# A change to a kernel

A Trainium2 kernel in Tile. Each change is traced through the code before it is run; then its result is given, and at the end why.

## The inputs

From the reference program:

~~~python
D_MODEL = 1024
BATCH = 1
SEQ = 256
DEPTH = 1
DEC_BATCH = 1
DEC_SEQ = 2048
PAST_LEN = 128
EPS = 1e-6
POOL_WINDOWS = (2, 4, 8, 16)
POOL_GROUPS = len(POOL_WINDOWS)
POOL_WIDTH = D_MODEL
POOL_GDIM = POOL_WIDTH // POOL_GROUPS
FOUR_GROUPS = 4
FOUR_WIDTH = D_MODEL // 2
FOUR_GDIM = FOUR_WIDTH // FOUR_GROUPS
ATTN_HEADS = 4
ATTN_WIDTH = D_MODEL // 2
HEAD_DIM = ATTN_WIDTH // ATTN_HEADS
N_MEM = 256
N_BRANCH = 3
IN_SPLITS = (POOL_WIDTH, POOL_WIDTH, FOUR_WIDTH, FOUR_WIDTH, ATTN_WIDTH, ATTN_WIDTH, N_BRANCH * D_MODEL)
IN_WIDTH = sum(IN_SPLITS)
kernel_name = "gated_pool_fourier_memxattn_encoder"
_drawn_inputs = setup_inputs
def setup_inputs(seed: int = 0) -> dict:
    key = jax.random.key(seed)
    ks = jax.random.split(key, 20)
    f32 = jnp.float32
    nrm = lambda k, shp, s: jax.random.normal(k, shp, f32) * s
    return {
        'x_prompt': nrm(ks[0], (BATCH, SEQ, D_MODEL), 1.0),
        'x_sample': nrm(ks[1], (DEC_BATCH, DEC_SEQ, D_MODEL), 1.0),
        'mem_prompt': nrm(ks[2], (BATCH, N_MEM, D_MODEL), 1.0),
        'mem_sample': nrm(ks[3], (DEC_BATCH, N_MEM, D_MODEL), 1.0),
        'norm_in': 1.0 + nrm(ks[4], (DEPTH, D_MODEL), 0.05),
        'norm_mem': 1.0 + nrm(ks[5], (DEPTH, D_MODEL), 0.05),
        'w_in': nrm(ks[6], (DEPTH, D_MODEL, IN_WIDTH), D_MODEL ** -0.5),
        'w_pool_grp': nrm(ks[7], (DEPTH, POOL_GROUPS, POOL_GDIM, POOL_GDIM), POOL_GDIM ** -0.5),
        'pool_scale': 1.0 + nrm(ks[8], (DEPTH, POOL_WIDTH), 0.05),
        'w_four_grp': nrm(ks[9], (DEPTH, FOUR_GROUPS, FOUR_GDIM, FOUR_GDIM), FOUR_GDIM ** -0.5),
        'w_kv': nrm(ks[10], (DEPTH, D_MODEL, 2 * ATTN_WIDTH), D_MODEL ** -0.5),
        'w_pool_out': nrm(ks[11], (DEPTH, POOL_WIDTH, D_MODEL), POOL_WIDTH ** -0.5),
        'w_four_out': nrm(ks[12], (DEPTH, FOUR_WIDTH, D_MODEL), FOUR_WIDTH ** -0.5),
        'w_attn_out': nrm(ks[13], (DEPTH, ATTN_WIDTH, D_MODEL), ATTN_WIDTH ** -0.5),
        'b_gate': nrm(ks[14], (DEPTH, N_BRANCH * D_MODEL), 0.1),
        'w_o': nrm(ks[15], (DEPTH, D_MODEL, D_MODEL), D_MODEL ** -0.5),
        'norm_f': 1.0 + nrm(ks[16], (D_MODEL,), 0.05),
    }
def setup_inputs(seed=0):
    import zlib
    import numpy as np
    out = dict(_drawn_inputs(seed))
    spreads = {}
    factors = {'norm_mem': 8.0, 'pool_scale': 4.466, 'b_gate': 4.364}
    for name, (base, spread) in spreads.items():
        noise = np.random.default_rng([zlib.crc32(name.encode()), seed]).standard_normal(out[name].shape)
        drawn = base * np.exp(spread * noise) if base else spread * noise
        out[name] = __import__('jax').numpy.asarray(drawn.astype(out[name].dtype))
    for name, factor in factors.items():
        out[name] = (out[name] * factor).astype(out[name].dtype)
    return out
~~~

## The kernel

This version passes the check below. Parts that the changes do not touch are left out, as marked.

~~~python
import math
from contextlib import ExitStack
import numpy as np
import concourse.bass as bass
import concourse.tile as tile
from concourse import mybir
from concourse.masks import make_identity
from concourse._compat import with_exitstack
F32 = mybir.dt.float32
F32R = mybir.dt.float32r
AF = mybir.ActivationFunctionType
ALU = mybir.AluOpType
AX = mybir.AxisListType
P = 128
D = 1024
SP_, SS = 256, 2048
T = SP_ + SS
NB = 3
TB = T // NB
H = TB // 2
# ... lines 21 to 24 left out
PV0, PG0, FV0, FG0, Q0, AG0, MG0 = 0, 1024, 2048, 2560, 3072, 3584, 4096
@with_exitstack
def tile_hybrid_encoder(
    ctx: ExitStack,
    tc: tile.TileContext,
    x_prompt, x_sample, mem_prompt, mem_sample, norm_in, norm_mem, w_in, w_pool, pool_scale,
# ... lines 31 to 33 left out
):
    nc = tc.nc
    left = dict(side="left")
    right = dict(side="right")
    perm = tc.alloc_tile_pool(name="perm", bufs=1, **left)
    psum = tc.alloc_tile_pool(name="psum", bufs=4, space=bass.MemoryType.PSUM)
    dram = tc.alloc_tile_pool(name="dram", bufs=1, space=bass.MemoryType.DRAM)
# ... lines 41 to 46 left out
    def temp(name):
        return perm.tile([P, D], F32, tag="temp", name=name, bufs=7)
    def col(name, k=1):
        return perm.tile([P, 4], F32, tag="col", name=name, bufs=16)[:, :k]
    wp_d = dram.tile([D, D], F32, tag="wp", name="wp_d")
    xr_d = dram.tile([6, P, 2048], F32, tag="xr", name="xr_d")
    xq_d = dram.tile([9, P, 7, D], F32R, tag="xq", name="xq_d")
    q_d = dram.tile([4, P, 2, T], F32R, tag="qd", name="q_d")
    zb_d = dram.tile([4, P, 2, T], F32R, tag="zbd", name="zb_d")
    za_d = dram.tile([8, P, 2, T], F32R, tag="zad", name="za_d")
    ag_d = dram.tile([4, P, T], F32, tag="agd", name="ag_d")
# ... lines 58 to 60 left out
    ms_d = dram.tile([2, D, 512], F32R, tag="ms", name="ms_d")
    kv_d = dram.tile([2, 4, P, D], F32R, tag="kv", name="kv_d")
# ... lines 63 to 78 left out
    def split(hi, lo, src):
        nc.scalar.copy(hi, src)
        nc.vector.tensor_sub(lo, src, hi.bitcast(F32))
    class Stream:
# ... lines 83 to 86 left out
        def add(self, ap, width=D):
            self.src.append((ap, width))
            return len(self.src) - 1
        def load_upto(self, i):
            while self.loaded <= min(i, (self.limit or len(self.src)) - 1):
# ... lines 92 to 95 left out
                if len(ap.shape) == 3:
                    v = v.rearrange("p (a b) -> p a b", a=ap.shape[1])
# ... lines 98 to 100 left out
        def raw(self, i):
            self.load_upto(i)
            self.split_n = max(self.split_n, i + 1)
            return self.raws.pop(i)
        def split_upto(self, i):
            while self.split_n <= min(i, (self.limit or len(self.src)) - 1):
# ... lines 107 to 109 left out
                if k in self.alloc:
                    hl = self.alloc[k](k)
                else:
                    hl = hl_tile(f"hl{k}")
                t = self.raws.pop(k)
                split(hl[:, 0, :width], hl[:, 1, :width], t[:, :width])
                self.hls[k] = hl
                self.split_n += 1
                self.load_upto(k + 4)
        def get(self, i):
            self.split_upto(i + 2)
            return self.hls.pop(i)
    st = Stream()
    ring = {"extra": None, "raw": 0, "hl": 0}
    def raw_tile(name):
        ring["raw"] += 1
        if ring["extra"] and ring["raw"] % 5 == 0:
            return ring["extra"].tile([P, D], F32, tag="raw", name=name)
        return perm.tile([P, D], F32, tag="raw", name=name, bufs=4)
    def hl_tile(name):
        ring["hl"] += 1
        if ring["extra"] and ring["hl"] % 5 in (0, 3):
            return ring["extra"].tile([P, 2, D], F32R, tag="hl", name=name, bufs=2)
        return perm.tile([P, 2, D], F32R, tag="hl", name=name, bufs=3)
# ... lines 134 to 138 left out
    e_pv[0].append(st.add(w_in[0:P, PV0:PV0 + 512], 512))
    e_wp = [st.add(w_pool[0:512, :].rearrange("(a p) f -> p a f", p=P))]
    for d in range(1, 8):
        e_pv[0].append(st.add(w_in[d * P:(d + 1) * P, PV0:PV0 + 512], 512))
        if d >= 6:
            e_fv.append(st.add(ftile(w_in, FV0 + (d - 6) * P)))
    e_fv += [st.add(ftile(w_in, FV0 + g * P)) for g in (2, 3)]
    for ci in range(1, len(chunks)):
        for j in range(2):
            e_tok["x", ci, j] = st.add(x_rows(2 * chunks[ci] + j))
        if ci in MEM_AT:
            e_tok["m", ci, 0] = st.add(m_rows(MEM_AT[ci]))
    e_four = st.add(w_four.rearrange("(g p) f -> p g f", p=P), 512)
    e_wp.append(st.add(w_pool[512:1024, :].rearrange("(a p) f -> p a f", p=P)))
    for d in range(8):
        e_pv[1].append(st.add(w_in[d * P:(d + 1) * P, PV0 + 512:PV0 + D], 512))
    e_v = [st.add(w_kv[256 * i:256 * (i + 1), 512:1024].rearrange("(a p) f -> p a f", p=P)) for i in range(4)]
# ... lines 156 to 163 stand in the diff
                  for c in range(4)]
    e_pair = [[[st.add(ftile(w, c0)) for w, c0, _, _ in pr] for pr in pairs] for _ in range(NB)]
    n_pair = len(st.src)
    eb = []
    for b in range(NB):
        e = {"ya": []}
        e["yb"] = [st.add(ftile(w_four_out, c * P), 512) for c in range(8)]
        e["yc"] = [st.add(ftile(w_attn_out, c * P), 512) for c in range(8)]
        e["ya"] = [st.add(ftile(w_pool_out, c * P)) for c in range(8)]
        e["wo"] = [[st.add(w_o[d * P:(d + 1) * P, :]) for d in range(8)]
                   for _ in range(2)]
        eb.append(e)
    def rms_r(ss, k, nm):
        ms, sd, y, t, r = (col(f"{nm}_{q}", k) for q in ("ms", "sd", "y", "t", "r"))
        nc.vector.tensor_scalar(out=ms, in0=ss, scalar1=1.0 / D, scalar2=EPS, op0=ALU.mult, op1=ALU.add)
# ... lines 179 to 198 left out
    fvw = lf.tile([P, 4, 2, D], F32R, tag="fvw", name="fvw")
    lx = tc.alloc_tile_pool(name="lx", bufs=2, **left)
# ... lines 201 to 204 left out
    def bcast(name, src):
        t = temp(name)
        nc.scalar.dma_start(t, bass.AP(src.tensor, src.offset, [[0, P], [1, D]]))
        return t
    def fold_w(h):
        t = st.raw(e_wp[h])
        split(wpl_t[:, 0], wpl_t[:, 1], t.rearrange("p (a b) -> p a b", a=4))
        st.load_upto(e_wp[h] + 4)
    def fold_tr(h, d):
        i = e_pv[h][d]
        src = st.raw(i)
# ... lines 216 to 218 left out
        hl = hl_tile(f"pvT{h}_{d}")
        split(hl[:, 0, :512], hl[:, 1, :512], ps[:, 0, :])
        st.load_upto(i + 4)
        return hl
    def fold_mm(h, d, hl):
        ps = mm_tile(f"pfold{h}_{d}")
        for g in range(2):
            for k in range(2):
                i = 2 * g + k
                for s, (a, c) in enumerate(SPLITS):
                    nc.tensor.matmul(ps[:, 0, g * 256:(g + 1) * 256], lhsT=hl[:, a, i * P:(i + 1) * P],
                                     rhs=wpl_t[:, c, i, :], start=(k == 0 and s == 0), stop=(k == 1 and s == 2))
        out = temp(f"wfold{h}_{d}")
# ... lines 232 to 234 left out
    def prep(kind, ci, j, t=None):
# ... lines 236 to 239 left out
        nm = f"{kind}{ci}_{j}"
        ss = col(f"ss{nm}")
        xn = temp(f"xn{nm}")
        nc.scalar.activation(xn, t, AF.Square, accum_out=ss)
        r = rms_r(ss, 1, f"r{nm}")
# ... lines 245 to 249 left out
    def prep_all(ci):
        out = [prep("x", ci, 0), prep("x", ci, 1)]
        if ci in MEM_AT:
            out.append(prep("m", ci, 0))
        return out
    def transpose8(xn, nm):
        ps = mm_tile(f"pxt{nm}")
# ... lines 257 to 259 left out
    def spill(dst, a, t, c0, n):
        nc.gpsimd.dma_start(dst[a].rearrange("(d p) t -> p d t", p=P)[:, :, c0:c0 + n], t)
    V, G = nc.vector, nc.gpsimd
    def x_sums(x, ta, tb):
        x11, x21, x12, x22 = x
        V.tensor_sub(ta[:, 0], x12, x11)
        V.tensor_sub(ta[:, 1], x22, ta[:, 0])
        V.tensor_sub(tb[:, 0], x22, x12)
        V.tensor_sub(tb[:, 1], x21, ta[:, 1])
    def quarters(src):
        return [src[j][:, 4 * h:4 * h + 4, :].rearrange("p d t -> p (d t)") for j in range(2) for h in range(2)]
    def trans(ci, xn):
        c = chunks[ci]
        xc = lx.tile([P, 2, 2, 2, 512], F32R, tag="xc", name=f"xc{ci}")
        src = []
        for j in range(2):
            ps = transpose8(xn[j], f"{ci}_{j}")
            r = temp(f"xr{ci}_{j}")
            nc.scalar.copy(r, ps.rearrange("p d t -> p (d t)"))
            src.append(r.rearrange("p (d t) -> p d t", d=8))
            v = ps.rearrange("p (h d) t -> p h (d t)", h=2)
            split(xc[:, j, :, 0, :], xc[:, j, :, 1, :], v)
# ... lines 282 to 295 stand in the diff
        hl = hl_tile(f"mhl{ci}").rearrange("p a (d t) -> p a d t", d=8)
        split(hl[:, 0], hl[:, 1], transpose8(xn, f"m{ci}"))
        for a in range(2):
            spill(ms_d, a, hl[:, a], mt * P, P)
    def fv_mm(hl, ps, groups):
        for g in groups:
            o = flat(ps)[:, g * 256:(g + 1) * 256]
            for d in range(8):
                for s, (a, b) in enumerate(SPLITS):
                    nc.tensor.matmul(o, lhsT=fvw[:, g, a, d * P:(d + 1) * P], rhs=hl[:, :, d // 4, b, (d % 4) * P:(d % 4 + 1) * P],
# ... lines 306 to 324 left out
    hl = fold_tr(0, 0)
    fold_w(0)
    x0 = []
    for j in range(2):
        x0.append(temp(f"x0_{j}"))
# ... lines 330 to 332 left out
    def load_fvw(g):
        t = st.raw(e_fv[g])
        split(fvw[:, g, 0, :], fvw[:, g, 1, :], t)
        st.load_upto(e_fv[g] + 4)
    for d in range(8):
        nxt = fold_tr(0, d + 1) if d < 7 else None
        fold_mm(0, d, hl)
        hl = nxt
        if d in (1, 2):
            xn.append(prep("x", 0, d - 1, x0[d - 1]))
# ... lines 343 to 346 left out
    def make_csw(cs):
        t = st.raw(e_four)
        w4 = hl_tile("w4")
        split(w4[:, 0, :512], w4[:, 1, :512], t[:, :512])
        st.load_upto(e_four + 4)
        ps = mm_tile("pcsw")
        for q in range(2):
            for s, (a, c) in enumerate(SPLITS):
# ... lines 355 to 358 left out
    hl = trans(0, xn)
# ... lines 360 to 363 left out
    for ci in range(nchunk):
        ps = mm_tile(f"pfv{ci}")
        fv_mm(hl, ps, (0, 1))
# ... lines 367 to 375 left out
        fv_mm(hl, ps, (2, 3))
        fv_post(chunks[ci], ps)
        if ci == nchunk - 3:
            cs = perm.tile([P, 2, 2, P], F32R, tag="temp", name="cs", bufs=7)
# ... lines 380 to 383 left out
        if ci >= 1 and tabs:
            t, src = tabs.pop(0)
            nc.gpsimd.dma_start(t, src)
        hl = nhl
# ... lines 388 to 396 left out
    def leaf_odd(g):
        e, o = fe[:, g, :], fo[:, g, :]
        lo = lq.tile([P, D], F32, tag="hodd", name=f"hodd{g}", bufs=2)
# ... lines 400 to 402 left out
        (V if g == 0 else G).tensor_add(v[:, 1, :, ::-1], o[:, 1:513].rearrange("p (m q) -> p m q", q=2),
                                        o[:, 1023:511:-1].rearrange("p (m q) -> p m q", q=2))
        return lo
    def leaf_even(g):
# ... lines 407 to 413 left out
        le = lq.tile([P, D], F32, tag="heven", name=f"heven{g}", bufs=2)
# ... lines 415 to 417 left out
        V.tensor_add(v[:, 0], mq(E[:, 0:256]), mq(E[:, 512:256:-1]))
        V.tensor_sub(v[:, 1], mq(E[:, 0:256]), mq(E[:, 512:256:-1]))
        V.tensor_sub(v[:, 2], mq(E[:, 516:772]), mq(E[:, 1028:772:-1]))
        V.tensor_add(v[:, 3, :, ::-1], mq(E[:, 517:773]), mq(E[:, 1027:771:-1]))
# ... lines 422 to 430 left out
    def u_step(g, lv, sel, nm):
        ps = mm_tile(f"pu_{nm}{g}")
        n = len(sel)
        for i, q in enumerate(sel):
            nc.tensor.matmul(flat(ps)[:, i * P:(i + 1) * P], lhsT=lv[:, i * P:(i + 1) * P],
                             rhs=csw[:, q, g * P:(g + 1) * P], start=True, stop=True)
        src = flat(ps)[:, :n * P]
        if nm == "m":
            u = lq.tile([P, 384], F32, tag="um", name=f"um{g}", bufs=2)
            nc.scalar.copy(u, src)
        elif nm == "e":
            u = lq.tile([P, D], F32, tag="ue", name=f"ue{g}", bufs=2)
            nc.scalar.copy(u, src)
        else:
            u = hl_tile(f"u_{nm}{g}")
            split(u[:, 0, :], u[:, 1, :], src)
        return u
    def dft(o, terms):
        n = len(terms)
        for i, (u, k, t, j) in enumerate(terms):
            for s, (a, c) in enumerate(SPLITS):
                nc.tensor.matmul(o, lhsT=u[:, a, k * P:(k + 1) * P], rhs=t[:, j, c, :],
                                 start=(i == 0 and s == 0), stop=(i == n - 1 and s == 2))
    def dft_odd(g, u):
        ps = mm_tile(f"pdo{g}")
        for h, t in enumerate((podd, qodd)):
# ... lines 457 to 459 left out
    def comb_odd(g, ps):
        pc, f = temp(f"pco{g}"), temp(f"fo{g}")
        x = lq.tile([P, 2, 2, 257], F32, tag="x", name=f"xo{g}", bufs=2)
        pc3 = pc[:, :512].rearrange("p (h j) -> p h j", h=2)
        ps3 = ps[:, 1, :].rearrange("p (h j) -> p h j", h=2)
        nc.scalar.copy(pc[:, :512], ps[:, 0, :])
        V.tensor_add(x[:, 0, :, :256], pc3, ps3)
        V.tensor_sub(x[:, 1, :, :256], pc3, ps3)
        v = f.rearrange("p (s j) -> p s j", s=2)
        V.tensor_sub(v[:, :, 0:256], x[:, :, 0, :256], x[:, :, 1, :256])
        V.tensor_add(v[:, ::-1, 511:255:-1], x[:, :, 0, :256], x[:, :, 1, :256])
        nc.sync.dma_start(fo_d[g * P:(g + 1) * P, :], f)
    def dft_even(g, u, um):
        pe, po, pm = mm_tile(f"pee{g}"), mm_tile(f"peo{g}"), mm_tile(f"pem{g}")
        for q, ps in enumerate((pe, po)):
# ... lines 475 to 485 left out
    def comb_even(g, pe, po, pm):
        pc, f = temp(f"pce{g}"), temp(f"fe{g}")
        x = lq.tile([P, 2, 2, 257], F32, tag="x", name=f"xe{g}", bufs=2)
        pc3 = pc[:, :514].rearrange("p (h j) -> p h j", h=2)
        nc.scalar.copy(pc3, pe[:, :, :257])
        V.tensor_add(x[:, 0], pc3, po[:, :, :257])
        V.tensor_sub(x[:, 1], pc3, po[:, :, :257])
        v = f.rearrange("p (s i t) -> p s i t", s=2, t=2)
        V.tensor_sub(v[:, :, 0:128, 0], x[:, :, 0, 0:128], x[:, :, 1, 0:128])
        V.tensor_add(v[:, ::-1, 255:127:-1, 0], x[:, :, 0, 1:129], x[:, :, 1, 1:129])
        V.tensor_sub(v[:, :, 0:128, 1], x[:, :, 0, 129:257], x[:, :, 1, 129:257])
        V.tensor_add(v[:, ::-1, 255:127:-1, 1], x[:, :, 0, 129:257], x[:, :, 1, 129:257])
        nc.sync.dma_start(fe_d[g * P:(g + 1) * P, :], f)
        pr = temp(f"pcp{g}")
        nc.scalar.copy(pr[:, 0:128], pm[:, 0, :128])
        nc.scalar.copy(pr[:, 256:257], pm[:, 0, 128:129])
        V.tensor_sub(pr[:, 128:256], pr[:, 0:128], pm[:, 1, :128])
        V.tensor_add(pr[:, 383:256:-1], pr[:, 1:128], pm[:, 1, 1:128])
        nc.sync.dma_start(fp_d[g * P:(g + 1) * P, :], pr[:, 128:384])
    hl = fold_tr(1, 0)
    ho = he = hm = uo = None
    for d in range(8):
        nxt = fold_tr(1, d + 1) if d < 7 else None
        fold_mm(1, d, hl)
        hl = nxt
# ... lines 511 to 525 left out
            load_mn(mn_t[g], g)
        if g < 2:
            ho = leaf_odd(g + 2)
        pe = dft_even(g, ue, um)
        if g < 3:
            ue, um = u_step(g + 1, he, CSE, "e"), u_step(g + 1, hm, (0, 0, 1), "m")
        comb_even(g, *pe)
        if g < 2:
            he, hm = leaf_even(g + 2)
# ... lines 535 to 541 stand in the diff
        xop[o] = t
        fill_xop(b, o)
# ... lines 544 to 555 stand in the diff
    for i in range(4):
        w = st.get(e_v[i])
        for k in range(2):
            d = 2 * i + k
            for m in range(4):
                for s, (a, c) in enumerate(SPLITS):
# ... lines 562 to 568 stand in the diff
        for a in range(2):
            for m in range(2):
                nc.gpsimd.dma_start(
                    kv_d[r, :, :, 512 + a * 256 + m * P:512 + a * 256 + (m + 1) * P].rearrange("h p c -> p h c"),
                    hl[:, a, m * 512:(m + 1) * 512].rearrange("p (h c) -> p h c", h=4))
    for h in range(4):
        w = st.get(e_k[h])
        ps = mm_tile(f"pk{h}")
        for d in range(8):
            for s, (a, c) in enumerate(SPLITS):
                nc.tensor.matmul(ps[:, 0, :], lhsT=w[:, a, d * P:(d + 1) * P], rhs=mn(c, d),
                                 start=(d == 0 and s == 0), stop=(d == 7 and s == 2))
        kt = lmb.tile([P, 2, 512], F32R, tag="kt", name=f"kt{h}", bufs=2)
        split(kt[:, 0, :], kt[:, 1, :], ps[:, 0, :])
# ... lines 583 to 590 stand in the diff
    la = tc.alloc_tile_pool(name="la", bufs=1, reuse_waits="tile", **left)
    psg = tc.alloc_tile_pool(name="psg", bufs=1, space=bass.MemoryType.PSUM, reuse_waits="tile")
    def ld_tile(pool, name, bufs):
        return pool.tile([P, 800], F32, tag="ld", name=name, bufs=bufs)
    def half_tile(name):
        return la.tile([P, 2, 512], F32R, tag="half", name=name, bufs=2)
    for t in (ld_tile(la, "ld_", 2), half_tile("half_")):
        del t
    ring.update(extra=la, raw=0, hl=0)
# ... lines 600 to 607 stand in the diff
        if not halves:
            t = hl_tile(name).rearrange("p h (a f) -> p h a f", a=2)
            halves.extend((t[:, 0], t[:, 1]))
        return halves.pop(0)
    UW = 784
    def temp_half(name):
        return perm.tile([P, 2, 512], F32R, tag="temp", name=name, bufs=7)
    def z_store(dst, src, b, nm, tile_of=half_tile):
        for hf in range(2):
            t = tile_of(f"{nm}_{hf}")
# ... lines 618 to 623 stand in the diff
            nc.gpsimd.dma_start(t[:, 0:256], fp_d[rows, :])
            nc.gpsimd.dma_start(t[:, 256:512], fe_d[rows, 0:256])
            nc.gpsimd.dma_start(t[:, 512:768], fo_d[rows, 0:256])
        else:
            i0 = 256 + H * (b - 1)
            nc.gpsimd.dma_start(t[:, 0:H], fe_d[rows, i0:i0 + H])
            nc.gpsimd.dma_start(t[:, H:2 * H], fo_d[rows, i0:i0 + H])
    def gate_four(o, f, b):
        if b == 0:
            parts = ((slice(0, 256), slice(0, 256)), (slice(256, TB, 2), slice(256, 512)),
                     (slice(257, TB, 2), slice(512, 768)))
        else:
# ... lines 636 to 641 stand in the diff
            self.kinds = [pr[2:] for pr in pairs[i]]
            self.ps, self.ops, self.w = {}, {}, None
            self.out = None
        def raws(self):
            if self.w is None:
                i0, i1 = e_pair[self.b][self.i]
                r0, r1 = st.raw(i0), st.raw(i1)
                self.w = {"A11": r0[:, :512], "A12": r0[:, 512:], "A21": r1[:, :512], "A22": r1[:, 512:]}
            return self.w
        def prep(self, op):
            w = self.raws()
            if op == "S3":
                self.tb = temp(f"tb{self.nm}")
                w["S3"], w["S4"] = self.tb[:, :512], self.tb[:, 512:]
                V.tensor_sub(w["S3"], w["A11"], w["A21"])
            elif op == "S2":
                self.ta = temp(f"ta{self.nm}")
                w["S1"], w["S2"] = self.ta[:, :512], self.ta[:, 512:]
                V.tensor_add(w["S1"], w["A21"], w["A22"])
                V.tensor_sub(w["S2"], w["S1"], w["A11"])
            elif op == "S4":
                V.tensor_sub(w["S4"], w["A12"], w["S2"])
            t = w_half(f"w{op}_{self.nm}")
            split(t[:, 0, :], t[:, 1, :], w[op])
            self.ops[op] = t
            if op == "A22":
                st.load_upto(e_pair[self.b][self.i][1] + 5)
        def mm(self, p):
            tag, op, xo, first = PROD[p]
            if first:
                self.ps[tag] = psg.tile([P, 512], F32, tag=f"g{tag}", name=f"g{tag}_{self.nm}",
                                        bufs=2 if tag == "y" else 3)
            o = self.ps[tag][:, :384]
            w, x = self.ops.pop(op), xop[xo]
            for d in range(4):
                for s, (a, c) in enumerate(SPLITS):
# ... lines 678 to 680 left out
        def keep(self, nm):
            t = la.tile([P, 384], F32, tag="keep", name=f"{nm}_{self.nm}", bufs=5)
            nc.scalar.copy(t, self.ps["x"][:, :384])
            return t
        def act(self, k, out, src):
            _, _, kind, idx = pairs[self.i][k]
            if kind in FUNC:
                bias = vecT[:, idx:idx + 1] if kind == "g" else 0.0
                nc.scalar.activation(out, src, FUNC[kind], bias=bias)
            elif out is not src:
                nc.scalar.copy(out, src)
        def store(self, k):
# ... lines 693 to 702 stand in the diff
            def v(ap):
                return ap[:, :384].rearrange("p (c t) -> p c t", c=3)
            if self.out is None:
                self.out = [la.tile([P, 3, 2, P], F32, tag="out", name=f"out{k}_{self.nm}", bufs=4) for k in range(2)]
            o0, o1 = self.out
            if p == 1:
                if self.kinds[0][0] == "fg":
                    self.four = [ld_tile(la, f"four{k}_{self.nm}", 2) for k in range(2)]
                    for k in range(2):
                        load_four(self.four[k], self.kinds[k][1], self.b)
                self.s1 = self.keep("s1")
            elif p == 6:
                self.u2 = self.keep("u2")
            elif p == 5:
                u4 = self.keep("u4")
                V.tensor_add(o1[:, :, 1, :], v(u4), v(self.ps["z"]))
            elif p == 2:
                V.tensor_add(o0[:, :, 0, :], v(self.s1), v(self.ps["y"]))
            elif p == 3:
                self.act(0, o0[:, :, 1, :], v(self.ps["x"]))
                if pairs[self.i][0][2] in FUNC:
                    self.act(0, o0[:, :, 0, :], o0[:, :, 0, :])
                self.store(0)
            elif p == 4:
                V.tensor_add(o1[:, :, 0, :], v(self.u2), v(self.ps["z"]))
                if pairs[self.i][1][2] in FUNC:
# ... lines 729 to 746 stand in the diff
            nc.gpsimd.memset(U[:, 0:8], 0.0)
            nc.gpsimd.memset(U[:, 264:272], 0.0)
            nc.gpsimd.dma_start(U[:, 8:264], pv_d[c][:, 0:256])
            nc.gpsimd.dma_start(U[:, 272:792], pv_d[c][:, 256:776])
        else:
            n = min(T, TB * (b + 1) + HALO) - (TB * b - HALO)
            if n < UW:
# ... lines 754 to 780 stand in the diff
    seq = []
    for b in range(NB):
        pr = plist[b]
        seq += [(q, p) for p in ALONE for q in pr[:2]]
        for n in range(2, NP - 2):
            seq += [(pr[n + dn], p) for dn, p in ORDER if n + dn >= 2]
        tail = [(pr[NP - 3], 3), (pr[NP - 3], 4)]
        for p in ALONE:
            seq += [(q, p) for q in pr[NP - 2:]]
            if tail:
                seq.append(tail.pop(0))
    last_use = {}
# ... lines 793 to 817 stand in the diff
    psum = tc.alloc_tile_pool(name="psum2", bufs=4, space=bass.MemoryType.PSUM, reuse_waits="tile")
    ring["extra"] = None
    lb = tc.alloc_tile_pool(name="lb", bufs=1, reuse_waits="tile", **left)
    nf = lb.tile([P, D], F32, tag="nf", name="nf")
    lw = tc.alloc_tile_pool(name="lw", bufs=1, reuse_waits="tile", **left)
    rz = tc.alloc_tile_pool(name="rz", bufs=1, reuse_waits="tile", **right)
    st.limit = None
    def zt(k, name):
        return rz.tile([P, 2, TB], F32R, tag=f"z{k}", name=name, bufs=(4, 4, 5)[k])
    def load_z(k, name, src, b, eng=nc.gpsimd):
        t = zt(k, name)
        eng.dma_start(t.bitcast(F32), src[:, :, b * TB:(b + 1) * TB].bitcast(F32))
        return t
    def load_zb(b, eng=nc.gpsimd):
        return [load_z(0, f"zb{b}_{g}", zb_d[g], b, eng) for g in range(4)]
    def v2(ap):
        return ap.rearrange("p (a b) -> p a b", a=2)
    def z_split(z, src):
        split(z[:, 0, :], z[:, 1, :], src)
    def load_cols(src, name, b):
        t = ld_tile(lw, name, 5)
        nc.sync.dma_start(t[:, :TB], src[:, b * TB:(b + 1) * TB])
        return t
    ZC = ((0, H), (H, H))
    def proj(i, rhs, nd, nm):
        w = st.get(i)
        ps = mm_tile(nm)
        for d in range(nd):
            for s, (a, c) in enumerate(SPLITS):
                for j, (c0, n) in enumerate(ZC):
# ... lines 848 to 852 left out
    class Attention:
        def __init__(self, b):
            self.b = b
            self.k, self.v, self.q, self.sm, self.pT, self.zc = {}, {}, {}, {}, {}, {}
            self.sg = {}
# ... lines 858 to 861 left out
        def load(self, h):
            b = self.b
            for r in self.reqs():
                t = lw.tile([P, 2, 256], F32R, tag="k", name=f"k{b}_{h}_{r}", bufs=4)
                nc.gpsimd.dma_start(t, kv_d[r, h, :, 0:512].rearrange("p (a m) -> p a m", a=2))
                self.k[h, r] = t
        def load_v(self, h):
            b = self.b
            for r in self.reqs():
                t = lw.tile([P, 2, 2, P], F32R, tag="v", name=f"v{b}_{h}_{r}", bufs=4)
                nc.gpsimd.dma_start(t, kv_d[r, h, :, 512:1024].rearrange("p (a m c) -> p a m c", a=2, m=2))
                self.v[h, r] = t
        def load_q(self, h, eng=nc.gpsimd):
            self.q[h] = load_z(2, f"q{self.b}_{h}", q_d[h], self.b, eng)
        def scores(self, h):
            b, q = self.b, self.q.pop(h)
            for hf in range(2):
                ps = mm_tile(f"ps{b}_{h}_{hf}")
                for t in range(3):
                    tt = 3 * hf + t
                    for s, (a, c) in enumerate(SPLITS):
# ... lines 883 to 889 left out
                pe = temp(f"pe{b}_{h}_{hf}")
# ... lines 891 to 898 left out
        def turn(self, h):
            b = self.b
            for hf in range(2):
                ps = mm_tile(f"pt{b}_{h}_{hf}")
                pe = self.sm.pop((h, hf))
                for m in range(2):
                    for t in range(3):
                        nc.tensor.transpose(ps[:, m, t * P:(t + 1) * P],
                                            pe[:, t * 256 + m * P:t * 256 + (m + 1) * P], ident)
                z = zt(2, f"pT{b}_{h}_{hf}")
                split(v2(z[:, 0, :]), v2(z[:, 1, :]), ps[:, :, :H])
                self.pT[h, hf] = z
        def values(self, h):
            b = self.b
            sg = self.sg.pop(h)
            ps = mm_tile(f"po{b}_{h}")
            for hf in range(2):
                z = self.pT.pop((h, hf))
                segs = ((0, 256, 0), (256, 128, 1)) if (b == 0 and hf == 0) else ((0, H, 1),)
                for c0, n, r in segs:
                    for m in range(2):
                        for s, (a, c) in enumerate(SPLITS):
                            nc.tensor.matmul(ps[:, hf, c0:c0 + n], lhsT=self.v[h, r][:, a, m, :],
                                             rhs=z[:, c, m * H + c0:m * H + c0 + n],
                                             start=(m == 0 and s == 0), stop=(m == 1 and s == 2))
            nc.vector.tensor_mul(v2(sg[:, :TB]), v2(sg[:, :TB]), ps[:, :, :H])
# ... lines 925 to 941 stand in the diff
    at.load(0)
    at.load_q(0, nc.sync)
    nc.scalar.dma_start(nf, bass.AP(norm_f.tensor, norm_f.offset, [[0, P], [1, D]]))
    for b in range(NB):
        e = eb[b]
        last = b == NB - 1
        class Loads:
            def __init__(self, todo, ahead):
                self.todo, self.ahead, self.done = todo, ahead, []
            def get(self, i):
                while len(self.done) <= min(i + self.ahead, len(self.todo) - 1):
                    k = len(self.done)
                    self.done.append(self.todo[k](k))
                return self.done[i]
        def gates(k, ahead=3):
            return Loads([lambda c, k=k, b=b: load_cols(g_d[8 * k + c], f"g{k}_{b}_{c}", b) for c in range(8)], ahead)
        lg = gates(1, 2)
        if b == 0:
            lg.get(0)
            partial = None
        for c in range(8):
            sg = lg.get(c)
            ps = proj(e["yb"][c], y_rhs(zb), 4, f"pyb{b}_{c}")
# ... lines 965 to 972 stand in the diff
            nc.vector.tensor_add(partial[:, c, :], partial[:, c, :], sg[:, :TB])
        lg = gates(2)
        for c in range(8):
            za[c] = load_z(0 if c < 4 else 2, f"za{b}_{c}", za_d[c], b)
        for c in range(8):
            sg = lg.get(c)
            merge(c, sg, proj(e["yc"][c], y_rhs(at.zc), 4, f"pyc{b}_{c}"))
        m = {}
        lg = gates(0, 1)
        for c in range(8):
            sg = lg.get(c)
            merge(c, sg, proj(e["ya"][c], y_rhs(za), 8, f"pya{b}_{c}"))
            m[c] = zt(1 if c < 4 else 2, f"m{b}_{c}")
# ... lines 986 to 992 stand in the diff
            at.load(0)
            at.load_q(0)
        if last:
            lw.release()
            rw = tc.alloc_tile_pool(name="rw", bufs=1, reuse_waits="tile", **left)
            for i in e["wo"][0][2:]:
                st.alloc[i] = lambda k: rw.tile([P, 2, D], F32R, tag="wo", name=f"wo{k}", bufs=6)
        def load_x(t):
            x = temp(f"xr{t}")
# ... lines 1002 to 1010 left out
        def o_post(t, h, ps, eng):
            nc.vector.tensor_add(h, h, flat(ps))
            junk = temp(f"hq{t}")
# ... lines 1014 to 1019 left out
        for gr in range(2):
            tts = [6 * b + 3 * gr + t for t in range(3)]
            xt = [load_x(t) for t in tts]
            if last and gr == 1:
                for t, h in zip(tts[:2], xt):
# ... lines 1025 to 1028 left out
                t, h = tts[2], xt[2]
                junk = temp(f"hq{t}")
# ... lines 1031 to 1048 left out
            for d in range(8):
                w = st.get(e["wo"][gr][d])
                wres.append(w)
                for t in range(3):
                    o_mm(tts[t], ps[t], d, w)
            for t in range(3):
                o_post(tts[t], xt[t], ps[t], nc.gpsimd)
# ... lines 1056 to 1068 left out
def _table(fn, ns, ks, scale, width=None):
# ... lines 1070 to 1072 left out
    if width is not None and width > t.shape[1]:
        t = np.concatenate([t, np.zeros((t.shape[0], width - t.shape[1]))], 1)
    r = -t.shape[0] % P
    if r:
        t = np.concatenate([t, np.zeros((r, t.shape[1]))], 0)
    s = _split12(t).reshape(2, -1, P, t.shape[1])
# ... lines 1079 to 1128 left out
_SHAPES = {
    "x_prompt": (SP_, D), "x_sample": (SS, D), "mem_prompt": (256, D), "mem_sample": (256, D),
    "norm_in": (D,), "norm_mem": (D,), "w_in": (D, 7168), "w_pool_grp": (D, 256), "pool_scale": (D,),
    "w_four_grp": (512, P), "w_kv": (D, D), "w_pool_out": (D, D), "w_four_out": (512, D),
    "w_attn_out": (512, D), "b_gate": (3072,), "w_o": (D, D), "norm_f": (D,),
}
_CONSTS = ["t_cs", "t_podd", "t_qodd", "t_evn", "t_p44x", "t_pp", "t_pq", "t_edge"]
_OUTS = [(SP_, D), (SS, D)]
def kernel(**inputs):
    import concourse.bacc as _bacc
    from concourse.bass_utils import run_bass_kernel_spmd as _run
# ... lines 1140 to 1142 left out
    for name in list(_SHAPES) + _CONSTS:
# ... lines 1144 to 1146 left out
        args.append(nc.dram_tensor(f"in_{name}_dram", a.shape, mybir.dt.from_np(a.dtype), kind="ExternalInput").ap())
    for i, shape in enumerate(_OUTS):
        args.append(nc.dram_tensor(f"out_{i}_dram", shape, F32, kind="ExternalOutput").ap())
    with tile.TileContext(nc, schedule_with_timeline_sim=True) as tc:
        with tc.manual_schedule(engines={mybir.EngineType.Pool}):
# ... lines 1152 to 1154 left out
    return y[0].reshape(1, SP_, D), y[1].reshape(1, SS, D)
~~~

## The check

Each version is built for the chip and then run in the instruction-level simulator with its race detector on. The run must end, and the outputs must be finite and agree with the reference within bounds. A version can fail by a data race, a semaphore race, a deadlock, NaN or inf, wrong values, a read of memory that it has not written, or a refusal by the build. The simulator fills memory that was never written with NaN and refuses most reads of bytes that still belong to an earlier tile. Tile gives a tile its slot at its first write; tiles of one tag take their slots in the order in which the code first writes them, while other ready work may be reordered; a deadlock over slots is found when the kernel is built.

## Change 1, to the kernel above

~~~diff
--- before.py
+++ after.py
@@ -156,8 +156,8 @@
     e_k = [st.add(ftile(w_kv, h * P)) for h in range(4)]
     st.limit = len(st.src)
     pairs = [((wp_d, c * P, "pv", c), (wp_d, (c + 4) * P, "pv", c + 4)) for c in range(4)]
+    pairs += [((w_in, FG0 + g * P, "fg", g), (w_in, FG0 + (g + 2) * P, "fg", g + 2)) for g in range(2)]
     pairs += [((w_in, PG0 + c * P, "pg", c), (w_in, PG0 + (c + 4) * P, "pg", c + 4)) for c in range(4)]
-    pairs += [((w_in, FG0 + g * P, "fg", g), (w_in, FG0 + (g + 2) * P, "fg", g + 2)) for g in range(2)]
     pairs += [((w_in, Q0 + h * P, "q", h), (w_in, AG0 + h * P, "ag", h)) for h in range(4)]
     for k in (1, 2, 0):
         pairs += [((w_in, MG0 + 1024 * k + c * P, "g", 8 * k + c), (w_in, MG0 + 1024 * k + (c + 4) * P, "g", 8 * k + c + 4))
@@ -282,14 +282,14 @@
             if c >= 3:
                 nc.gpsimd.dma_start(xr_d[c - 3][:, j * D:(j + 1) * D], r)
         if c < 3:
-            nc.gpsimd.dma_start(xq_d[c][:, 0:2, :], xc[:, 0].rearrange("p h a f -> p h (a f)"))
-            nc.gpsimd.dma_start(xq_d[c][:, 2, :], xc[:, 1, 1].rearrange("p a f -> p (a f)"))
+            nc.gpsimd.dma_start(xq_d[c][:, 0:3:2, :], xc[:, 0].rearrange("p h a f -> p h (a f)"))
+            nc.gpsimd.dma_start(xq_d[c][:, 1, :], xc[:, 1, 1].rearrange("p a f -> p (a f)"))
             ts = [temp(f"xt{ci}_{k}").rearrange("p (o f) -> p o f", o=2) for k in range(2)]
             x_sums(quarters(src), *ts)
             for k in range(2):
                 hl = hl_tile(f"xth{ci}_{k}").rearrange("p o (a f) -> p o a f", a=2)
                 split(hl[:, :, 0, :], hl[:, :, 1, :], ts[k])
-                nc.gpsimd.dma_start(xq_d[c][:, 3 + 2 * k:5 + 2 * k, :], hl.rearrange("p o a f -> p o (a f)"))
+                nc.gpsimd.dma_start(xq_d[c][:, 3 + k:6 + k:2, :], hl.rearrange("p o a f -> p o (a f)"))
         return xc
     def trans_mem(ci, xn):
         mt = MEM_AT[ci]
@@ -535,7 +535,7 @@
     lq.release()
     rp.release()
     rx = tc.alloc_tile_pool(name="rx", bufs=1, reuse_waits="tile", **right)
-    XOPS = (0, 5, 4, 1, 3, 2, 6)
+    XOPS = (0, 4, 5, 2, 3, 1, 6)
     xop = {}
     def load_xop(b, o):
         t = rx.tile([P, 3, 2, 4, P], F32R, tag=f"xo{o}", name=f"xo{b}_{o}")
@@ -544,12 +544,15 @@
     def fill_xop(b, o):
         nc.gpsimd.dma_start(xop[o].rearrange("p c a d t -> p c (a d t)"),
                             xq_d[3 * b:3 * b + 3].rearrange("c p o f -> p c o f")[:, :, o, :])
-    for o in XOPS:
-        xop[o] = rx.tile([P, 3, 2, 4, P], F32R, tag=f"xo{o}", name=f"xo0_{o}")
+    def fill_all():
+        for o in XOPS:
+            xop[o] = rx.tile([P, 3, 2, 4, P], F32R, tag=f"xo{o}", name=f"xo0_{o}")
+            fill_xop(0, o)
     lmb = tc.alloc_tile_pool(name="lmb", bufs=1, reuse_waits="tile", **left)
     for i in range(3, 4):
         mn_t.append(lmb.tile([P, 2, 2, 512], F32R, tag=f"mn{i}", name=f"mn{i}"))
         load_mn(mn_t[i], i)
+    fill_all()
     def mn(c, d):
         return mn_t[d // 2][:, c, d % 2, :]
     pv = [mm_tile("pv0"), mm_tile("pv1")]
@@ -562,7 +565,6 @@
                     nc.tensor.matmul(pv[m // 2][:, m % 2, :], lhsT=mn(a, d)[:, m * P:(m + 1) * P],
                                      rhs=w[:, c, k * 512:(k + 1) * 512],
                                      start=(d == 0 and s == 0), stop=(d == 7 and s == 2))
-        fill_xop(0, XOPS[i])
     for r in range(2):
         hl = lmb.tile([P, 2, D], F32R, tag="vhl", name=f"vhl{r}", bufs=1)
         split(hl[:, 0, :], hl[:, 1, :], flat(pv[r]))
@@ -583,8 +585,6 @@
         for r in range(2):
             nc.gpsimd.dma_start(kv_d[r, h, :, 0:512].rearrange("p (a m) -> p a m", a=2),
                                 kt[:, :, r * 256:(r + 1) * 256])
-        if h < 3:
-            fill_xop(0, XOPS[4 + h])
     lmb.release()
     lm.release()
     psum.release()
@@ -600,8 +600,8 @@
     st.limit = n_pair
     DST = {"ag": ag_d, "pv": pv_d, "pg": pg_d, "g": g_d}
     FUNC = {"ag": AF.Silu, "fg": AF.Silu, "pg": AF.Silu, "g": AF.Sigmoid}
-    PROD = {1: ("x", "A11", 0, True), 6: ("x", "S2", 4, False), 5: ("x", "S1", 3, False), 3: ("x", "S4", 2, False),
-            2: ("y", "A12", 1, True), 7: ("z", "S3", 5, True), 4: ("z", "A22", 6, False)}
+    PROD = {1: ("x", "A11", 0, True), 6: ("x", "S2", 5, False), 5: ("x", "S1", 3, False), 3: ("x", "S4", 1, False),
+            2: ("y", "A12", 2, True), 7: ("z", "S3", 4, True), 4: ("z", "A22", 6, False)}
     ORDER = ((0, 1), (0, 7), (-1, 3), (0, 6), (-1, 4), (0, 2), (0, 5))
     halves = []
     def w_half(name):
@@ -618,6 +618,7 @@
             split(t[:, 0, :H], t[:, 1, :H], src[:, hf * H:(hf + 1) * H])
             c0 = b * TB + hf * H
             nc.gpsimd.dma_start(dst[:, :, c0:c0 + H], t[:, :, :H])
+            yield 0.3, 1
     def load_four(t, g, b):
         rows = slice(g * P, (g + 1) * P)
         if b == 0:
@@ -636,6 +637,7 @@
             parts = ((slice(0, TB, 2), slice(0, H)), (slice(1, TB, 2), slice(H, 2 * H)))
         for so, sf in parts:
             V.tensor_mul(o[:, so], o[:, so], f[:, sf])
+            yield 0.3, 0
     class Pair:
         def __init__(self, b, i):
             self.b, self.i, self.nm = b, i, f"{b}_{i}"
@@ -693,10 +695,12 @@
             _, _, kind, idx = pairs[self.i][k]
             b, o = self.b, self.out[k].rearrange("p c j t -> p (c j t)")
             if kind == "q":
-                z_store(q_d[idx], o, b, f"qs{self.nm}")
+                side.insert(0, [0, z_store(q_d[idx], o, b, f"qs{self.nm}")])
             elif kind == "fg":
-                gate_four(o, self.four[k], b)
-                z_store(zb_d[idx], o, b, f"zs{self.nm}_{k}")
+                def gated():
+                    yield from gate_four(o, self.four[k], b)
+                    yield from z_store(zb_d[idx], o, b, f"zs{self.nm}_{k}")
+                side.insert(0, [0, gated()])
             else:
                 nc.gpsimd.dma_start(DST[kind][idx][:, b * TB:(b + 1) * TB], o)
         def post(self, p):
@@ -729,18 +733,26 @@
                     self.act(1, o1, o1)
                 self.store(1)
     def x_prep(c):
-        src = []
-        for j in range(2):
-            t = temp(f"xl{c}_{j}")
-            nc.gpsimd.dma_start(t, xr_d[c - 3][:, j * D:(j + 1) * D])
-            src.append(t.rearrange("p (d t) -> p d t", d=8))
-        x = quarters(src)
-        ts = [temp(f"xt{c}_{k}").rearrange("p (o f) -> p o f", o=2) for k in range(2)]
-        x_sums(x, *ts)
-        for o, v in enumerate((x[0], x[1], x[3], ts[0][:, 0], ts[0][:, 1], ts[1][:, 0], ts[1][:, 1])):
-            hl = half_tile(f"xp{c}_{o}")
-            split(hl[:, 0, :], hl[:, 1, :], v)
-            nc.gpsimd.dma_start(xq_d[c][:, o, :], hl.rearrange("p a f -> p (a f)"))
+        for e in range(2):
+            x = temp(f"xl{c}_{e}").rearrange("p (o f) -> p o f", o=4)
+            src = xr_d[c - 3].rearrange("p (j h e f) -> p j h e f", j=2, h=2, e=2)
+            nc.gpsimd.dma_start(x[:, 0:2, :], src[:, :, 0, e, :])
+            nc.gpsimd.dma_start(x[:, 2:4, :], src[:, ::-1, 1, e, :])
+            yield 0, 3
+            t = temp(f"xt{c}_{e}").rearrange("p (o f) -> p o f", o=4)
+            V.tensor_sub(t[:, 0:2], x[:, 1:3], x[:, 0:2])
+            yield 0.3, 0
+            V.tensor_sub(t[:, 2], x[:, 2], t[:, 0])
+            V.tensor_sub(t[:, 3], x[:, 3], t[:, 2])
+            yield 0.35, 0
+            dst = xq_d[c].rearrange("p o (a e f) -> p o a e f", a=2, e=2)
+            for o, v in ((0, x[:, 0:1]), (1, x[:, 2:4]), (3, t[:, 0:2]), (5, t[:, 2:4])):
+                n = v.shape[1]
+                hl = half_tile(f"xp{c}_{e}_{o}").rearrange("p o (a f) -> p o a f", a=2)[:, :n]
+                split(hl[:, :, 0, :], hl[:, :, 1, :], v)
+                for q in range(n):
+                    nc.gpsimd.dma_start(dst[:, o + q, :, e, :], hl[:, q])
+                yield 0.3, 1
     def pooling(pool, bufs, store, b, c):
         U, sg = ld_tile(pool, f"U{b}_{c}", bufs), ld_tile(pool, f"pgl{b}_{c}", bufs)
         if b == 0:
@@ -754,27 +766,32 @@
                 nc.gpsimd.memset(U[:, n:UW], 0.0)
             nc.gpsimd.dma_start(U[:, 0:n], pv_d[c][:, TB * b - HALO:TB * b - HALO + n])
         nc.gpsimd.dma_start(sg[:, :TB], pg_d[c][:, b * TB:(b + 1) * TB])
+        yield 0, 4
         uw = 792 if b == 0 else UW
         g = c // 2
         w = 2 << g
         psc = vecT[:, 24 + c:25 + c]
         s = temp(f"s2_{b}_{c}")
         V.tensor_add(s[:, 1:uw], U[:, 0:uw - 1], U[:, 1:uw])
+        yield 0.47, 0
         sh = 1
         for lvl in range(g):
             sn = temp(f"s{4 << lvl}_{b}_{c}")
             V.tensor_add(sn[:, 2 * sh:uw - 2 * sh], s[:, sh:uw - 3 * sh], s[:, 3 * sh:uw - sh])
             s = sn
             sh *= 2
+            yield 0.47, 0
         edges = {0: ((8, 0), (256, 1), (272, 0)), 1: (), 2: ((768, 1),)}[b]
         for j0, side in edges:
             V.tensor_mul(s[:, j0:j0 + 8], s[:, j0:j0 + 8], edge[:, g, side, :])
         V.scalar_tensor_tensor(out=s[:, 8:uw - 8], in0=s[:, 8:uw - 8], scalar=1.0 / w, in1=U[:, 8:uw - 8],
                                op0=ALU.mult, op1=ALU.subtract)
+        yield 0.5, 0
         for o0, s0, n in (((0, 8, 256), (256, 272, 512)) if b == 0 else ((0, 8, TB),)):
             V.scalar_tensor_tensor(out=sg[:, o0:o0 + n], in0=s[:, s0:s0 + n], scalar=psc,
                                    in1=sg[:, o0:o0 + n], op0=ALU.mult, op1=ALU.mult)
-        store(sg[:, :TB])
+        yield 0.47, 0
+        yield from store(sg[:, :TB])
     ALONE = (1, 7, 6, 2, 5, 3, 4)
     NP = len(pairs)
     plist = [[Pair(b, i) for i in range(NP)] for b in range(NB)]
@@ -793,25 +810,49 @@
     for k, (q, p) in enumerate(seq):
         last_use[q.b, PROD[p][2]] = k
     POOL_C = (0, 6, 1, 7, 2, 4, 3, 5)
+    def beside(b, i):
+        todo = []
+        if b > 0 and i == 6:
+            todo += [pooling(la, 2, lambda v, c=c: z_store(za_d[c], v, b - 1, f"za{b - 1}_{c}"), b - 1, c) for c in POOL_C]
+        if b + 1 < NB and i == 2:
+            todo += [x_prep(3 * (b + 1) + k) for k in range(3)]
+        return [[0, t] for t in todo]
+    side, debt = [], 0.0
+    left_over = []
+    OWN = {"A11": 0.3, "S3": 0.6, "S2": 0.95, "S4": 0.6, "A22": 0.3, "A12": 0.3, "S1": 0.3}
     AHEAD = 8
-    with tc.manual_schedule(engines={mybir.EngineType.PE}):
-        for k in range(-AHEAD, len(seq)):
+    hand = {getattr(mybir.EngineType, e) for e in ("PE", "DVE", "Activation")}
+    with tc.manual_schedule(engines=hand):
+        for k in range(-AHEAD, len(seq) + 1):
+            if k > 0:
+                q, p = seq[k - 1]
+                q.post(p)
+                if p in (5, 2, 4):
+                    debt += 0.27
             if k + AHEAD < len(seq):
                 q, p = seq[k + AHEAD]
                 q.prep(PROD[p][1])
-            if k < 0:
+                debt += OWN[PROD[p][1]]
+            if k < 0 or k == len(seq):
                 continue
             q, p = seq[k]
             q.mm(p)
-            q.post(p)
-            if p == 5 and q.b + 1 < NB and q.i in (6, 12, 18):
-                x_prep(3 * (q.b + 1) + (6, 12, 18).index(q.i))
-            if p == 5 and q.b > 0 and 5 <= q.i < 20 and q.i % 2:
-                c = POOL_C[(q.i - 5) // 2]
-                pooling(la, 2, lambda v, b=q.b - 1, c=c: z_store(za_d[c], v, b, f"za{b}_{c}"), q.b - 1, c)
+            if p == 1:
+                left_over.append((q.b, q.i, len(side)))
+                side += beside(q.b, q.i)
+            debt = max(0.0, debt - 1.0)
+            while side and debt < 0.8 and side[0][0] <= k:
+                try:
+                    cost, wait = next(side[0][1])
+                    debt += cost
+                    side[0][0] = k + wait + 1 if wait else k
+                except StopIteration:
+                    side.pop(0)
             o = PROD[p][2]
             if q.b + 1 < NB and last_use[q.b, o] == k:
                 load_xop(q.b + 1, o)
+    print(left_over)
+    assert not side, (len(side), left_over)
     la.release()
     psg.release()
     rx.release()
@@ -925,17 +966,17 @@
             self.zc[h] = zt(1, f"zc{b}_{h}")
             z_split(self.zc[h], sg[:, :TB])
         def step(self, i):
-            if 1 <= i - 1 < 5:
-                self.values(i - 2)
-            if 0 <= i - 1 < 4:
-                self.turn(i - 1)
-                self.load_v(i - 1)
-                self.sg[i - 1] = load_cols(ag_d[i - 1], f"agl{self.b}_{i - 1}", self.b)
             if 0 <= i < 4:
                 self.scores(i)
                 if i + 1 < 4:
                     self.load(i + 1)
                     self.load_q(i + 1)
+            if 0 <= i - 2 < 4:
+                self.turn(i - 2)
+                self.load_v(i - 2)
+                self.sg[i - 2] = load_cols(ag_d[i - 2], f"agl{self.b}_{i - 2}", self.b)
+            if 0 <= i - 3 < 4:
+                self.values(i - 3)
     at = Attention(0)
     st.load_upto(eb[0]["yb"][3])
     zb = load_zb(0, nc.sync)
@@ -965,8 +1006,7 @@
             if c == 0:
                 partial = lw.tile([P, 8, TB], F32, tag="partial", name=f"partial{b}")
             nc.vector.tensor_mul(v2(partial[:, c, :]), v2(sg[:, :TB]), ps[:, :, :H])
-            if 1 <= c < 7:
-                at.step(c - 1)
+            at.step(c)
         za = {}
         def merge(c, sg, ps):
             nc.vector.tensor_mul(v2(sg[:, :TB]), v2(sg[:, :TB]), ps[:, :, :H])
@@ -986,7 +1026,9 @@
             z_split(m[c], partial[:, c, :])
             if c % 2 and not last:
                 pc = 4 * b + c // 2
-                pooling(lw, 5, lambda v, c=pc: z_store(za_d[c], v, NB - 1, f"za{NB - 1}_{c}", temp_half), NB - 1, pc)
+                for _ in pooling(lw, 5, lambda v, c=pc: z_store(za_d[c], v, NB - 1, f"za{NB - 1}_{c}", temp_half),
+                                 NB - 1, pc):
+                    pass
         if not last:
             zb = load_zb(b + 1)
             at = Attention(b + 1)
~~~

### Trace

1. The diff, hunk by hunk.
 - `pairs`: the two fg pairs move from indices 8, 9 to 4, 5; pg becomes 6..9; NP stays 26.
 - `trans`: the xq_d operand slots are renumbered (0:3:2, 1, 3+k:6+k:2).
 - `XOPS`, `PROD`: the same renumbering.
 - `fill_all`: all seven rx fills are issued after `load_mn` of mn3, instead of being spread over the kv loops.
 - `z_store`, `gate_four`, `x_prep`, `pooling` become generators. `Pair.store` puts fg and q work at the head of `side`.
 - Main loop: post comes one step late, DVE and Activation join PE in the manual schedule, and a debt counter paces `side`. Tags touched: out (4), half (2), ld (2), temp (7).
 - `Attention.step`: scores, turn and values are restaged. The lw pooling is drained in place.

2. Does the renumbering agree everywhere? Old order: x11, x21, x22, ta0, ta1, tb0, tb1. In `trans`, xc[:,0] (x11, x21) goes to 0, 2; xc[:,1,1] (x22) to 1; ta to 3, 5; tb to 4, 6. PROD then has S2 with 5 (ta1), S4 with 1 (x22), A12 with 2 (x21), S3 with 4 (tb0). All match, and `XOPS` is permuted the same way.

3. Does the new `x_prep` give the same seven? x[:,0:2] is x11, x12; the reversed j gives x22, x21 in 2, 3. t0 = x12-x11, t1 = x22-x12, t2 = x22-t0, t3 = x21-t2, that is ta0, tb0, ta1, tb1. They land at 3, 4, 5, 6, and x[:,2:4] at 1, 2. The half tile viewed as [P,2,2,256] fits `dst[:, o + q, :, e, :]`, [P,2,256]. Values agree.

4. Are names resolved? `side` inside `pooling` is a local loop name there and shadows nothing that function needs. `Pair.store` reads the outer `side`, assigned before the loop calls it. `gated` captures k, b and o, which are fixed per call. Generators passed through `store` are consumed by `yield from`, and the lw call drains its own. No fault here.

5. Is post one step late still before the next write of its accumulator? Consecutive seq entries belong to different pairs, and post(k-1) precedes mm(k). So `keep` of product 1 is traced before product 6 of that pair adds to the bank. Closed.

6. The ld tag: load_four of pair 5 comes at post(5,1), before the gates of pair 4, with bufs=2. The Pool DMA waits for gates that are later in the code. What stands before those gates on DVE must not need a later Pool instruction. Between iteration positions 1 and 5 of group 5, waits permit one x_prep half and one z half, so the two half slots suffice. The gates of pair 4's second output are then emitted. No cycle from this tag alone.

7. The out tag, bufs=4, two tiles per pair. First writes come in order 4.o0, 4.o1, 5.o0, 5.o1, 6.o0, 6.o1. So 6.o0, written by `V.tensor_add(o0[:, :, 0, :], ...)` in post(6,2), needs one tile of pair 4 fully read, and 6.o1 in post(6,5) needs both. Formerly gate and z_store were traced at once inside `store`. Now they are put off in `side`, and DVE keeps program order. Are pair 4's readers always emitted first?

8. Group G, positions 0..6, is (G,1),(G,7),(G-1,3),(G,6),(G-1,4),(G,2),(G,5). post(4,3) runs at iteration 3 of group 5, post(4,4) at 5; post(5,3) at 3 of group 6, post(5,4) at 5; post(6,2) at 6 of group 6; post(6,5) at 0 of group 7. Debt additions (post plus prep eight ahead) at positions 0..6: 0.87, 0.6, 0.95, 0.3, 0.3, 0.57, 0.57, each followed by minus 1, floored at 0.

9. Hand run, b=0, most favourable debt. An fg generator has three gate pieces of 0.3, then two z pieces of 0.3 that each make the head wait until k+2.
 - Group 5, pos 3: debt 0; gates 0.3, 0.6, 0.9; stop.
 - Pos 4: 0.2; z0 of 4.o0, 0.5; next eligible at pos 6.
 - Pos 5: 0.07; `side.insert(0, ...)` puts 4.o1's generator in front; its three gates, 0.97.
 - Pos 6: 0.54; z0 of 4.o1, 0.84; eligible at pos 1.
 - Group 6, pos 0: 0.71, head waits. Pos 1: 0.31; z1 of 4.o1, 0.61; eligible at pos 3. Pos 2: 0.56, head waits.
 - Pos 3: debt 0; pair 5's first generator is put in front; three gates, 0.9.
 - Pos 4: 0.2; its z0, 0.5. Pos 5: 0.07; pair 5's second generator in front; gates, 0.97.
 - Pos 6: post(6,2) first; then 0.54, z0 of 5.o1.
 - Group 7, pos 0: post(6,5).
 At that point z1 of 4.o0 has not been emitted: it sits behind both generators of pair 5 and the spent one of 4.o1.

10. Does another starting debt rescue it? With a larger debt at group 5 pos 3 (0.44), the gates spread over pos 3 and 4 and z0 comes at pos 4 at best. Since the debt is floored at 0 and a fourth piece would start at 0.9 or more, z0 never fits at pos 3, and z1 is eligible at pos 6 at the earliest, after the insertion at pos 5. A slower run also leaves 4.o1's z1 behind, so post(6,2) already blocks. Every path leaves 4.o0 with an unissued reader.

11. What does that do? The DVE write in post(6,5), or already post(6,2), waits for a slot of pair 4. The last reader of 4.o0 is `split` in `z_store`, whose `nc.vector.tensor_sub` is later in the code. `hand` holds DVE to that order, so neither can go. The Trainium skill's page on ScalarE and VectorE queues as strict FIFO (PSUM) adds that an instruction blocked in such a queue is not overtaken.

12. Remaining places, briefly. Can `assert not side` fire first? Side work in block 1 sums to about 40 units (x_prep 11, pooling 22, fg and q 7) against some 2.84 free per group over 26 groups, so `side` drains. xq_d for block 1 is written by about group 8, long before `load_xop`. `fill_all` only moves Pool DMAs earlier, after the mn3 load. `step` keeps scores, turn and values of each h in order over steps 0..6; step 7 does nothing.

13. Weighing. The renumbering and arithmetic hold. The certain fault is the circular wait on tag out in block 0: pair 6's output tile against pair 4's delayed store, on one ordered DVE stream. Slots are settled at build, before any simulation could show values. The forecast is a deadlock found when the kernel is built.

Verdict before the run: it deadlocks (chance of passing: 6 in 100).

### Result

The version deadlocked.

~~~text
DeadlockException: Deadlock detected!
Tile raw70_4073 (needed by I-4074, InstDMACopy from kernel.py::98) is waiting for a slot of tag 'raw' of pool 'la' (bufs=1); all of that tag's slots are held by raw65_3626.
Tile raw71_4075 (needed by I-4076, InstDMACopy from kernel.py::98) is waiting for a slot of tag 'raw' of pool 'perm' (bufs=4); all of that tag's slots are held by raw66_3779, raw67_3781, raw68_3925, raw69_3927.
Tile out1_0_6_3880 (needed by I-4007, InstTensorTensor from kernel.py::722) is waiting for a slot of tag 'out' of pool 'la' (bufs=4); all of that tag's slots are held by out0_0_4_3574, out0_0_5_3723, out0_0_6_3879, out1_0_5_3724.
If the tiles on a line above must be live at the same time, raise bufs= for their tag or give some of them another tag.
  line 1192, in kernel: with tile.TileContext(nc, schedule_with_timeline_sim=True) as tc:
~~~

## Trying a fix

Steps 9 to 11 found it: out1_0_6 waits on bufs=4 while out0_0_4 stays held; the raw lines follow. Stores need first-in order and shorter pauses. The ld tiles shared with the gates then need gates at once, load_four at p == 2, and pooling from pair 7.

~~~diff
--- before.py
+++ after.py
@@ -696,10 +696,9 @@
             b, o = self.b, self.out[k].rearrange("p c j t -> p (c j t)")
             if kind == "q":
-                side.insert(0, [0, z_store(q_d[idx], o, b, f"qs{self.nm}")])
+                side.insert(sum(len(s) > 2 for s in side), [0, z_store(q_d[idx], o, b, f"qs{self.nm}"), 1])
             elif kind == "fg":
-                def gated():
-                    yield from gate_four(o, self.four[k], b)
-                    yield from z_store(zb_d[idx], o, b, f"zs{self.nm}_{k}")
-                side.insert(0, [0, gated()])
+                for _ in gate_four(o, self.four[k], b):
+                    pass
+                side.insert(sum(len(s) > 2 for s in side), [0, z_store(zb_d[idx], o, b, f"zs{self.nm}_{k}"), 1])
             else:
                 nc.gpsimd.dma_start(DST[kind][idx][:, b * TB:(b + 1) * TB], o)
@@ -710,9 +709,9 @@
                 self.out = [la.tile([P, 3, 2, P], F32, tag="out", name=f"out{k}_{self.nm}", bufs=4) for k in range(2)]
             o0, o1 = self.out
+            if p == 2 and self.kinds[0][0] == "fg":
+                self.four = [ld_tile(la, f"four{k}_{self.nm}", 2) for k in range(2)]
+                for k in range(2):
+                    load_four(self.four[k], self.kinds[k][1], self.b)
             if p == 1:
-                if self.kinds[0][0] == "fg":
-                    self.four = [ld_tile(la, f"four{k}_{self.nm}", 2) for k in range(2)]
-                    for k in range(2):
-                        load_four(self.four[k], self.kinds[k][1], self.b)
                 self.s1 = self.keep("s1")
             elif p == 6:
@@ -813,5 +812,5 @@
     def beside(b, i):
         todo = []
-        if b > 0 and i == 6:
+        if b > 0 and i == 7:
             todo += [pooling(la, 2, lambda v, c=c: z_store(za_d[c], v, b - 1, f"za{b - 1}_{c}"), b - 1, c) for c in POOL_C]
         if b + 1 < NB and i == 2:
@@ -846,5 +845,5 @@
                     cost, wait = next(side[0][1])
                     debt += cost
-                    side[0][0] = k + wait + 1 if wait else k
+                    side[0][0] = k + wait
                 except StopIteration:
                     side.pop(0)
~~~

Pair 4's four z pieces are now emitted by about group 6 position 1, before pair 6 writes its outputs. Pair 5's four tiles load after both gates of pair 4, and pooling starts after pair 5's gates, so Pool waits only on emitted work. Hand estimates empty the side list near iteration 155 of block 1's 182 and 137 of block 2's. The risks are that estimate and an untested later fault in the restaged attention. Chance of passing: 66 in 100.

The patched version passed the check.

The run confirms that the `out` wait is gone and that `assert not side` holds; the patched version was not run on a chip. The patch cures the fault, and `side` still paces stores, `x_prep` and `pooling`. It gives up deferring the fg gates. The moves of `load_four` and pooling, and the shorter pauses, were not tested alone: the message names no `ld` wait, so their need is reasoned, not proven.

## Why change 1 failed

A tile's last reader must precede, on an engine ordered by hand, the write that needs its slot. The rule comes from the message and from `hand`, which keeps DVE in code order. Before the change, `store` issued the gates and both `z_store` halves in place, so the readers always came first; the `manual_schedule` calls named PE and Pool, not DVE.

On a chip. The build stops while the instructions are being ordered, so no program exists and nothing reaches a chip.

The trace in hindsight. The forecast was right. Steps 8 to 11 decided it. Recounted, the debts give the printed state, with the wait at post(6,5) rather than post(6,2).

Step 12, "written by about group 8", is false. In the failing version each `x_prep` half needs at least 12 loop positions (4 after the load, then four pieces of 2). Six halves take about 72 positions, ten groups from group 2, so about group 12 at the earliest.

The argument in step 12 that `side` drains does not hold as made. A block's 182 entries are worth 26 groups, but `range(2, NP - 2)` gives only 22 ORDER groups, pooling enters only at pair 6, and the sum leaves out the pauses, during which free positions can pass unused. `assert not side` holds in the patched version, whose pauses are one position shorter.

Step 5, "Consecutive seq entries belong to different pairs", is false: `ORDER` puts `(0, 1), (0, 7)` and `(0, 2), (0, 5)` of one pair side by side. Its conclusion stands, because `q.post(p)` of entry k - 1 is traced before `q.mm(p)` of entry k.

To carry over. When a tile's last reads are moved into a deferred queue while their engine is ordered by hand, run the queue and check that those reads are emitted before the write that reuses the slot. Inserting new work at the head can starve the oldest tile.
